# A change to a kernel

A Trainium2 kernel in Tile for eight cores. Each change is traced through the code before it is run; then its result is given, and at the end why.

## The inputs

From the reference program:

~~~python
D_MODEL = 1024
BATCH = 1
SEQ = 256
DEPTH = 1
D_MIX = 2 * D_MODEL
D_SSD = D_MIX // 2
D_SC = D_MIX - D_SSD
SSD_HEADDIM = 64
SSD_HEADS = D_SSD // SSD_HEADDIM
SSD_GROUPS = 4
SSD_HPG = SSD_HEADS // SSD_GROUPS
SSD_STATE = 128
SSD_CONV = 4
D_XBC = D_SSD + 2 * SSD_GROUPS * SSD_STATE
CHUNK = 128
SC_GROUPS = 16
SC_CONV = 3
N_META = 16
META_PAD = CHUNK - N_META
IN_COLS = D_SSD + D_XBC + SSD_HEADS + 3 * D_SC
N_EXPERT_GROUPS = 4
EXPERTS_PER_GROUP = 4
N_EXPERTS = N_EXPERT_GROUPS * EXPERTS_PER_GROUP
TOP_K = 2
D_EXPERT = 512
EPS = 1e-6
kernel_name = "hymba_ssd_shortconv_hier_moe_block"
_drawn_inputs = setup_float32
def setup_float32(seed: int = 0) -> dict:
    key = jax.random.key(0)
    ks = jax.random.split(key, 24)
    f32 = jnp.float32
    nrm = lambda k, shp, s: (jax.random.normal(k, shp, f32) * s)
    dt0 = jnp.exp(jax.random.uniform(ks[6], (DEPTH, SSD_HEADS), f32, np.log(1e-3), np.log(1e-1)))
    return {
        "x": jax.random.normal(ks[0], (BATCH, SEQ, D_MODEL), f32),
        "meta_tokens": nrm(ks[1], (N_META, D_MODEL), 1.0),
        "norm_mix": 1.0 + nrm(ks[2], (DEPTH, D_MODEL), 0.02),
        "w_in": nrm(ks[3], (DEPTH, D_MODEL, IN_COLS), D_MODEL ** -0.5),
        "ssd_conv_w": nrm(ks[4], (DEPTH, SSD_CONV, D_XBC), SSD_CONV ** -0.5),
        "ssd_conv_b": nrm(ks[5], (DEPTH, D_XBC), 0.02),
        "dt_bias": dt0 + jnp.log(-jnp.expm1(-dt0)),
        "A_log": jnp.log(jax.random.uniform(ks[7], (DEPTH, SSD_HEADS), f32, 1.0, 16.0)),
        "D_skip": 1.0 + nrm(ks[8], (DEPTH, SSD_HEADS), 0.1),
        "ssd_norm": 1.0 + nrm(ks[9], (DEPTH, D_SSD), 0.02),
        "sc_conv_w": nrm(ks[10], (DEPTH, SC_CONV, D_SC), SC_CONV ** -0.5),
        "sc_norm": 1.0 + nrm(ks[11], (DEPTH, D_SC), 0.02),
        "w_out": nrm(ks[12], (DEPTH, D_MIX, D_MODEL), D_MIX ** -0.5),
        "norm_ffn": 1.0 + nrm(ks[13], (DEPTH, D_MODEL), 0.02),
        "router_group_w": nrm(ks[14], (DEPTH, D_MODEL, N_EXPERT_GROUPS), D_MODEL ** -0.5),
        "router_group_b": nrm(ks[15], (DEPTH, N_EXPERT_GROUPS), 0.01),
        "router_expert_w": nrm(ks[16], (DEPTH, D_MODEL, N_EXPERTS), D_MODEL ** -0.5),
        "router_expert_b": nrm(ks[17], (DEPTH, N_EXPERTS), 0.01),
        "expert_w_gate": nrm(ks[18], (DEPTH, N_EXPERTS, D_MODEL, D_EXPERT), D_MODEL ** -0.5),
        "expert_w_up": nrm(ks[19], (DEPTH, N_EXPERTS, D_MODEL, D_EXPERT), D_MODEL ** -0.5),
        "expert_w_down": nrm(ks[20], (DEPTH, N_EXPERTS, D_EXPERT, D_MODEL), D_EXPERT ** -0.5),
        "norm_final": 1.0 + nrm(ks[21], (D_MODEL,), 0.02),
    }
def setup_float32(seed=0):
    import zlib
    import numpy as np
    out = dict(_drawn_inputs(seed))
    spreads = {}
    factors = {'ssd_conv_b': 2.734,
     'ssd_norm': 2.791,
     'sc_norm': 4.348,
     'norm_ffn': 3.066,
     'router_group_b': 64.0,
     'router_expert_b': 6.744,
     'norm_final': 7.586}
    for name, (base, spread) in spreads.items():
        noise = np.random.default_rng([zlib.crc32(name.encode()), seed]).standard_normal(out[name].shape)
        drawn = base * np.exp(spread * noise) if base else spread * noise
        out[name] = __import__('jax').numpy.asarray(drawn.astype(out[name].dtype))
    for name, factor in factors.items():
        out[name] = (out[name] * factor).astype(out[name].dtype)
    return out
def setup_inputs():
    return {k: jnp.asarray(v).astype(jnp.bfloat16) for k, v in setup_float32(0).items()}
~~~

## The kernel

This version passes the check below. Parts that the changes do not touch are left out, as marked.

~~~python
import numpy as np
import ml_dtypes
import concourse.bass as bass
from concourse import mybir
F32 = mybir.dt.float32
BF = mybir.dt.bfloat16
I32 = mybir.dt.int32
AF = mybir.ActivationFunctionType
# ... lines 9 to 15 stand in the diff
def _consts():
    p = np.arange(128)
    ident = np.eye(128, dtype=np.float32)
    triu = (p[:, None] <= p[None, :]).astype(np.float32)
    iota1 = np.broadcast_to(np.arange(1, 65, dtype=np.float32), (128, 64))
    kmask = np.zeros((128, 3, 2), np.float32)
    kmask[:16, 0] = 0.125
    kmask[:, 1:] = 0.125
# ... lines 24 to 30 stand in the diff
    iz = np.zeros((128, 64), np.float32)
    iz[np.arange(32), np.arange(32)] = 1.0
    b16 = np.concatenate([ident, striu, ones, lim, sel.reshape(128, 64), iz, iota1], 1)
    return f32, b16.astype(ml_dtypes.bfloat16)
def kernel(tc, ins, outs):
    nc = tc.nc
    V, S, G, T, SP = nc.vector, nc.scalar, nc.gpsimd, nc.tensor, nc.sync
    out = outs[0]
    cf_np, cb_np = _consts()
    cf_dram = nc.inline_tensor(cf_np, name="cf32")
# ... lines 41 to 47 stand in the diff
        _n = [0]
        def ps(shape, dt=F32):
            _n[0] += 1
# ... lines 51 to 56 stand in the diff
        xn = st([128, 2, 1024], BF, "xn")
        mt = st([16, 1024], BF, "mt")
        nm = st([8, 128], BF, "nm")
        cf = st([128, 262], F32, "cf")
# ... lines 61 to 68 left out
        S.dma_start(out=cb[:, 0:128], in_=cb_dram[:, 0:128])
        S.dma_start(out=nm[:], in_=ins["norm_mix"][0].rearrange("(r c) -> r c", c=128))
        S.activation(warm[:], onesf[:, 0:1], AF.Exp)
        for b in range(2):
            SP.dma_start(out=xn[:, b, :], in_=xin[0, b * 128 : b * 128 + 128, :])
        S.dma_start(out=mt[:], in_=ins["meta_tokens"][:, :])
        S.dma_start(out=cf[:], in_=cf_dram[:, :])
        S.dma_start(out=cb[:, 128:704], in_=cb_dram[:, 128:704])
        wz = st([128, 8, 130], BF, "wz")
        wB, wC, wX, wc, wh, wb = (st([128, 8, 128], BF, "w" + c) for c in ("B", "C", "X", "c", "h", "b"))
        def wcol(off, n):
            return w_in[0, :, bass.ds(off, n)].rearrange("(k p) c -> p k c", p=128)
        SP.dma_start(out=wz[:, :, 0:128], in_=wcol(pid * 128, 128))
        SP.dma_start(out=wz[:, :, 128:130], in_=wcol(3072 + pid * 2, 2))
        SP.dma_start(out=wB[:], in_=wcol(2048 + grp * 128, 128))
        SP.dma_start(out=wC[:], in_=wcol(2560 + grp * 128, 128))
        SP.dma_start(out=wX[:], in_=wcol(1024 + pid * 128, 128))
        SP.dma_start(out=wc[:], in_=wcol(4112 + pid * 128, 128))
        SP.dma_start(out=wh[:], in_=wcol(5136 + pid * 128, 128))
        SP.dma_start(out=wb[:], in_=wcol(3088 + pid * 128, 128))
# ... lines 89 to 91 left out
        S.dma_start(out=prow[18:26, :], in_=ins["norm_ffn"][0].rearrange("(r c) -> r c", c=128))
        dtb = st([128, 2], BF, "dtb")
        alog = st([128, 2], BF, "alog")
        dsk = st([128, 2], BF, "dsk")
        gss = st([128, 128], BF, "gss")
        gsc = st([128, 128], BF, "gsc")
        cw, cbias = ins["ssd_conv_w"], ins["ssd_conv_b"]
        G.dma_start(out=dtb[:], in_=bc(ins["dt_bias"][0, bass.ds(pid * 2, 2)], 128))
        G.dma_start(out=alog[:], in_=bc(ins["A_log"][0, bass.ds(pid * 2, 2)], 128))
        for i, off in enumerate((1024 + grp * 128, 1536 + grp * 128, pid * 128)):
            G.dma_start(out=prow[4 * i : 4 * i + 4, :], in_=cw[0, :, bass.ds(off, 128)])
            G.dma_start(out=prow[12 + i : 13 + i, :], in_=cbias[0:1, bass.ds(off, 128)])
        G.dma_start(out=prow[15:18, :], in_=ins["sc_conv_w"][0, :, bass.ds(pid * 128, 128)])
        G.dma_start(out=dsk[:], in_=bc(ins["D_skip"][0, bass.ds(pid * 2, 2)], 128))
        G.dma_start(out=gsc[:], in_=bc(ins["sc_norm"][0, bass.ds(pid * 128, 128)], 128))
        G.dma_start(out=gss[:], in_=bc(ins["ssd_norm"][0, bass.ds(pid * 128, 128)], 128))
        xo = st([32, 1024], BF, "xo")
        wr = st([128, 8, 20], BF, "wr")
        rbias = st([32, 20], BF, "rbias")
        gfin = st([32, 1024], BF, "gfin")
        wo = st([128, 16, 1024], BF, "wo")
        wov = ins["w_out"][0].rearrange("(k p) c -> p k c", p=128)
        stream = []
        def load(o, i):
            ins_ = SP.dma_start(out=o, in_=i).ins
            if len(stream) >= DEPTH:
                tc.add_manual_dep(
                    ins_, stream[-DEPTH],
                    mybir.DependencyInfo(mybir.DependencyClass.Sync, mybir.DependencyReason.DATA),
                    reason="bounded queue of weight loads",
# ... lines 122 to 129 stand in the diff
        SP.dma_start(out=wr[:, :, 0:4], in_=ins["router_group_w"][0].rearrange("(k p) c -> p k c", p=128))
        SP.dma_start(out=wr[:, :, 4:20], in_=ins["router_expert_w"][0].rearrange("(k p) c -> p k c", p=128))
        SP.dma_start(out=rbias[:, 0:4], in_=bc(ins["router_group_b"][0], 32))
        SP.dma_start(out=rbias[:, 4:20], in_=bc(ins["router_expert_b"][0], 32))
        load_wo(0, 8)
        SP.dma_start(out=gfin[:], in_=bc(ins["norm_final"][:], 32))
        wg = st([128, 2, 8, 512], BF, "wg")
        wu = st([128, 2, 8, 512], BF, "wu")
# ... lines 138 to 165 stand in the diff
            V.tensor_copy(gm[:], gmp[:])
            V.scalar_tensor_tensor(
                out=junk2[0:16, :], in0=mt[:], scalar=1.0, in1=mt[:], op0=OP.mult, op1=OP.mult,
                accum_out=ssq[0:16, 0:1],
            )
            S.activation(junk, xn[:, 0, :], AF.Square, accum_out=ssq[:, 1:2])
# ... lines 172 to 174 left out
            for k0 in (0, 2, 4, 6):
                tp = ps([128, 2, 256], BF)
                for b in range(2):
                    for k in range(2):
                        T.transpose(
                            tp[:, k, b * 128 : b * 128 + 128], xn[:, b, (k0 + k) * 128 : (k0 + k) * 128 + 128], ident,
                        )
                for k in range(2):
                    S.activation(uh[:, k0 + k, 16:272], tp[:, k, :], AF.Copy, scale=gm[:, k0 + k : k0 + k + 1])
                for k in range(2):
                    V.scalar_tensor_tensor(
                        out=ul[:, k0 + k, 16:272], in0=tp[:, k, :], scalar=gm[:, k0 + k : k0 + k + 1],
                        in1=uh[:, k0 + k, 16:272], op0=OP.mult, op1=OP.subtract,
                    )
            mp = ps([128, 8, 16], BF)
            for k in range(8):
                T.transpose(mp[:, k, :], mt[:, k * 128 : k * 128 + 128], ident[0:16, 0:16])
            V.tensor_tensor(out=mg[:], in0=mp[:], in1=gm[:, 0:8].unsqueeze(2).to_broadcast([128, 8, 16]), op=OP.mult)
            V.tensor_copy(uh[:, :, 0:16], mg[:])
            V.tensor_tensor(out=ul[:, :, 0:16], in0=mg[:], in1=uh[:, :, 0:16], op=OP.subtract)
            S.activation(junk, xn[:, 1, :], AF.Square, accum_out=ssq[:, 2:3])
            rr = st([128, 3], F32, "rr")
            rh = st([128, 3], F32, "rh")
            V.tensor_scalar(out=ssq[:], in0=ssq[:], scalar1=1.0 / 1024, scalar2=EPS, op0=OP.mult, op1=OP.add)
            G.tensor_tensor(out=rr[:], in0=ssq[:], in1=mhalf[:, 0:3], op=OP.pow)
            G.tensor_scalar(out=rh[:], in0=rr[:], scalar1=0.5, scalar2=None, op0=OP.mult)
            zP = [ps([128, 130]) for _ in range(2)]
            for k in range(8):
                for b in range(2):
                    for i, u in enumerate((uh, ul)):
                        T.matmul(
# ... lines 206 to 208 left out
            dtm = ps([128, 2])
            for k in range(8):
                for i, u in enumerate((uh, ul)):
                    T.matmul(
                        dtm[:], u[:, k, 0:128], wz[:, k, 128:130],
                        start=(k == 0 and i == 0), stop=(k == 7 and i == 1),
# ... lines 215 to 243 stand in the diff
                src = dtm[:] if kt == 0 else zP[kt - 1][:, 128:130]
                V.scalar_tensor_tensor(
# ... lines 246 to 339 stand in the diff
            V.tensor_tensor(out=M[:, :, 384:640], in0=cb2[:].unsqueeze(1).to_broadcast([128, 2, 256]), in1=L[:, :, 384:640], op=OP.mult)
            xtp = ps([128, 3, 128])
            for kt, c0 in enumerate((0, 16, 144)):
# ... lines 343 to 362 stand in the diff
                    for i, u in enumerate((uh, ul)):
                        T.matmul(
# ... lines 365 to 393 stand in the diff
                in1=s4[:].unsqueeze(2).to_broadcast([128, 4, 64]), op=OP.mult,
# ... lines 395 to 411 stand in the diff
                    hp[m // 4][:, m % 4, :], xo[:, m * 128 : m * 128 + 128], iz, start=(m % 4 == 0), stop=False,
                    skip_group_check=True,
                )
            yT = st([128, 16, 64], BF, "yT")
            def wout(k, m, last=False):
                T.matmul(
# ... lines 418 to 428 stand in the diff
            V.tensor_scalar(out=st4[:], in0=st4[:], scalar1=1.0 / 256, scalar2=EPS, op0=OP.mult, op1=OP.add)
            G.tensor_tensor(out=st4[:], in0=st4[:], in1=mhalf[0:32, 0:4], op=OP.pow)
            dg = st([32, 4, 32], F32, "dg")
            V.tensor_tensor(
                out=dg[:], in0=identf[0:32, 0:32].unsqueeze(1).to_broadcast([32, 4, 32]),
                in1=st4[:].unsqueeze(2).to_broadcast([32, 4, 32]), op=OP.mult,
            )
# ... lines 436 to 451 stand in the diff
                in1=rgb[:].unsqueeze(2).to_broadcast([128, 4, 2, 32]), op=OP.mult,
# ... lines 453 to 461 stand in the diff
            for i in range(2):
                sl = slice(4 * i, 4 * i + 4)
                V.tensor_reduce(out=hT[:, sl], in_=hp[i][:].rearrange("p m (s t) -> p m t s", s=2), axis=AX.X, op=OP.add)
                S.activation(hsq[:, sl], hT[:, sl], AF.Square)
                V.tensor_tensor(
                    out=hg[:, sl], in0=hT[:, sl], in1=pc[:, 18 + 4 * i : 22 + 4 * i].unsqueeze(2).to_broadcast([128, 4, 32]),
                    op=OP.mult,
                )
            qp = ps([32, 1])
            lgp = ps([32, 20])
            for m in range(8):
                T.matmul(qp[:], hsq[:, m, :], onesf[:, 0:1], start=(m == 0), stop=(m == 7))
            for m in range(8):
                T.matmul(lgp[:], hg[:, m, :], wrf[:, m, :], start=(m == 0), stop=(m == 7))
# ... lines 476 to 482 stand in the diff
            lg = st([32, 20], F32, "lg")
            V.scalar_tensor_tensor(out=lg[:], in0=lgp[:], scalar=r2[:], in1=rbias[:], op0=OP.mult, op1=OP.add)
            ngm = st([32, 1], F32, "ngm")
            gsum = st([32, 1], F32, "gsum")
# ... lines 487 to 491 left out
            V.tensor_scalar(out=pen[:], in0=lg[:, 0:4], scalar1=ngm[:], scalar2=0.0, op0=OP.add, op1=OP.is_lt)
            S.activation(gex[:], lg[:, 0:4], AF.Exp, bias=ngm[:], accum_out=gsum[:])
            V.scalar_tensor_tensor(
                out=em[:].rearrange("p (g e) -> p g e", e=4), in0=pen[:].unsqueeze(2).to_broadcast([32, 4, 4]),
                scalar=-1e30, in1=lg[:, 4:20].rearrange("p (g e) -> p g e", e=4), op0=OP.mult, op1=OP.add,
# ... lines 497 to 501 left out
            S.activation(s2[:, 0:512], hgn[0][:], AF.Copy, scale=r2[:])
            S.activation(eex[:], em[:], AF.Exp, bias=nm1[:])
            S.activation(s2[:, 512:1024], hgn[1][:], AF.Copy, scale=r2[:])
            esum = st([32, 1], F32, "esum")
            cmb = st([32, 16], F32, "cmb")
# ... lines 507 to 522 stand in the diff
            mskf = msk[:].rearrange("p b e -> p (b e)")
            T.matmul(pos[:], striu, mskf, start=True, stop=False, skip_group_check=True)
            T.matmul(pos[:, 2:4], onesb, msk[:, 0, :], start=False, stop=True, skip_group_check=True)
            posm = st([128, 4], F32, "posm")
            V.scalar_tensor_tensor(out=posm[:], in0=pos[:], scalar=1.0, in1=mskf, op0=OP.add, op1=OP.mult)
            P = st([128, 2, 128], BF, "P")
            Pw = st([128, 2, 128], BF, "Pw")
            for b in range(2):
                for e in range(2):
# ... lines 532 to 549 stand in the diff
            for b in range(2):
                for e in range(2):
                    j = 2 * b + e
                    V.tensor_scalar(
                        out=Pw[:, b, e * 64 : e * 64 + 64], in0=P[:, b, e * 64 : e * 64 + 64], scalar1=selwf[:, j : j + 1],
# ... lines 555 to 557 left out
            def scatter_matrix():
                spp = ps([128, 2, 128], BF)
                for b in range(2):
                    T.transpose(spp[:, b, :], Pw[:, b, :], ident)
                V.tensor_copy(Sc[:], spp[:])
            H = st([128, 2, 4, 64], BF, "H")
            for e in range(2):
                gp = ps([128, 4, 64])
                up = ps([128, 4, 64])
                for w, p in ((wg, gp), (wu, up)):
                    for f in range(4):
                        for m in range(8):
                            T.matmul(
                                p[:, f, :], w[:, e, m, f * 128 : f * 128 + 128], Xg[:, m, e * 64 : e * 64 + 64],
                                start=(m == 0), stop=(m == 7),
                            )
                gt = st([128, 4, 64], F32, f"gt{e}")
                S.activation(gt[:], gp[:], AF.Tanh, scale=0.5)
                V.scalar_tensor_tensor(out=gt[:], in0=gt[:], scalar=1.0, in1=gp[:], op0=OP.add, op1=OP.mult)
                V.tensor_tensor(out=H[:, e], in0=gt[:], in1=up[:], op=OP.mult)
# ... lines 578 to 625 stand in the diff
~~~

## The check

Each version is built for the chip and then run in the instruction-level simulator with its race detector on. The run must end, and the outputs must be finite and agree with the reference within bounds. A version can fail by a data race, a semaphore race, a deadlock, NaN or inf, wrong values, a read of memory that it has not written, or a refusal by the build. The simulator fills memory that was never written with NaN and refuses most reads of bytes that still belong to an earlier tile. Tile gives a tile its slot at its first write; tiles of one tag take their slots in the order in which the code first writes them, while other ready work may be reordered; a deadlock over slots is found when the kernel is built.

## Change 1, to the kernel above

~~~diff
--- before.py
+++ after.py
@@ -9,7 +9,7 @@
 OP = mybir.AluOpType
 AX = mybir.AxisListType
 EPS = 1e-6
-DEPTH = 3
+DEPTH = 4
 def input_shard_spec():
     e = (None, ("core_a", "core_b", "hbm"), None, None)
     return {"expert_w_gate": e, "expert_w_up": e, "expert_w_down": e}
@@ -24,7 +24,7 @@
     f32 = np.concatenate([ident, triu, kmask.reshape(128, 6)], 1)
     striu = (p[:, None] < p[None, :]).astype(np.float32)
     ones = np.ones((128, 128), np.float32)
-    lim = np.where(p[:, None] <= p[None, :], 0.0, -30000.0)
+    lim = np.where(p[:, None] <= p[None, :], 0.0, -1e30)
     sel = np.zeros((128, 2, 32), np.float32)
     for b in range(2):
         sel[p, b, b * 16 + p % 16] = 1.0
@@ -41,7 +41,8 @@
     cb_dram = nc.inline_tensor(cb_np, name="cb16")
     with (
         tc.sbuf_pool(name="sb", bufs=1) as sb,
-        tc.psum_pool(name="pp", bufs=8) as pp,
+        tc.psum_pool(name="pp", bufs=7) as pp,
+        tc.psum_pool(name="pw", bufs=1) as pw,
         nc.allow_non_contiguous_dma(reason="per-core parameter slices"),
         tc.manual_schedule(),
     ):
@@ -51,6 +52,13 @@
             return pp.tile(shape, dt, name=f"ps{_n[0]}", tag="ps")
         def st(shape, dt, name):
             return sb.tile(shape, dt, name=name)
+        wk = st([128, 512], BF, "wk")
+        V.memset(wk[:], 0.0)
+        wkp = pw.tile([128, 512], F32, name="wkp")
+        def keep_warm(n):
+            for _ in range(n):
+                T.matmul(wkp[:], wk[:, 0:128], wk[:], start=True, stop=True)
+        keep_warm(5)
         pid = nc.partition_id([mybir.EngineType.SP, mybir.EngineType.Pool, mybir.EngineType.DVE])
         grp = pid // 2
         xin, w_in = ins["x"], ins["w_in"]
@@ -122,8 +130,8 @@
                 )
             stream.append(ins_.name)
         def load_wo(lo, hi):
-            for k in range(lo, hi, 2):
-                load(wo[:, k : k + 2, :], wov[:, k : k + 2, :])
+            for k in range(lo, hi):
+                load(wo[:, k, :], wov[:, k, :])
         load_wo(8, 16)
         for b in range(2):
             SP.dma_start(out=xo[b * 16 : b * 16 + 16, :], in_=xin[0, bass.ds(pid * 16 + b * 128, 16), :])
@@ -138,28 +146,29 @@
         wd = st([128, 2, 4, 1024], BF, "wd")
         for e in range(2):
             for w, nme in ((wg, "expert_w_gate"), (wu, "expert_w_up")):
-                for k in range(0, 8, 4):
-                    load(w[:, e, k : k + 4], ins[nme][0, e].rearrange("(k p) c -> p k c", p=128)[:, k : k + 4])
-        for k in range(0, 4, 2):
+                for k in range(0, 8, 2):
+                    load(w[:, e, k : k + 2], ins[nme][0, e].rearrange("(k p) c -> p k c", p=128)[:, k : k + 2])
+        for k in range(4):
             for e in range(2):
-                load(wd[:, e, k : k + 2], ins["expert_w_down"][0, e].rearrange("(k p) c -> p k c", p=128)[:, k : k + 2])
+                load(wd[:, e, k], ins["expert_w_down"][0, e, k * 128 : k * 128 + 128, :])
         identf, triu, iota1 = cf[:, 0:128], cf[:, 128:256], cb[:, 640:704]
         kmask = cf[:, 256:262].rearrange("p (a b) -> p a b", b=2)
         ident, striu, onesb, lim = cb[:, 0:128], cb[:, 128:256], cb[:, 256:384], cb[:, 384:512]
         selb, iz = cb[:, 512:576], cb[0:32, 576:640]
         r0 = st([32, 8, 128], F32, "r0")
         r1 = st([32, 8, 129], F32, "r1")
-        U = st([128, 2, 1040], BF, "U")
-        r3 = st([128, 2, 1024], BF, "r3")
-        r4 = st([128, 2, 1026], BF, "r4")
+        U = st([128, 2, 1024], BF, "U")
+        cw_all = st([128, 2, 16], BF, "cw_all")
+        r3 = [st([128, 2, 512], BF, f"r3{c}") for c in range(2)]
+        r4 = st([128, 2, 1024], BF, "r4")
         with tc.collective(
             replica_groups=[list(range(8))],
-            shared_outs=[r0[:], r1[:], U[:], r3[:], r4[:]],
-            sems=5,
+            shared_outs=[r0[:], r1[:], U[:], cw_all[:], r3[0][:], r3[1][:], r4[:]],
+            sems=7,
         ) as cc:
             sems = cc.sems
-            s3 = st([128, 2, 1024], BF, "s3")
-            junk, junk2 = s3[:, 0, :], s3[:, 1, :]
+            junk = st([128, 1024], BF, "junk")
+            junk2 = junk
             gmp = ps([128, 8], BF)
             T.transpose(gmp[:], nm[:], ident[0:8, 0:8])
             gm = st([128, 8], F32, "gm")
@@ -215,29 +224,54 @@
                     )
             pcp = ps([128, 26], BF)
             T.transpose(pcp[:], prow[:], ident[0:26, 0:26])
+            rbp = ps([128, 272])
+            T.matmul(rbp[:, 0:16], rr[:, 0:1].to_broadcast([128, 128]), identf[:, 0:16], start=True, stop=True)
+            for b in range(2):
+                T.matmul(
+                    rbp[:, 16 + b * 128 : 144 + b * 128], rr[:, 1 + b : 2 + b].to_broadcast([128, 128]), identf,
+                    start=True, stop=True,
+                )
             pc = st([128, 26], F32, "pc")
             V.tensor_copy(pc[:], pcp[:])
             taps = [[pc[:, 4 * i + j : 4 * i + j + 1] for j in range(4)] for i in range(3)]
             cbi = [pc[:, 12 + i : 13 + i] for i in range(3)]
             sct = [pc[:, 15 + j : 16 + j] for j in range(3)]
-            def proj(w, n0=0):
+            def proj(w):
                 p = ps([128, 272])
                 for k in range(8):
                     for i, u in enumerate((uh, ul)):
-                        T.matmul(
-                            p[:, n0:272], w[:, k, :], u[:, k, n0:272],
-                            start=(k == 0 and i == 0), stop=(k == 7 and i == 1),
-                        )
+                        T.matmul(p[:], w[:, k, :], u[:, k, :], start=(k == 0 and i == 0), stop=(k == 7 and i == 1))
                 return p
             v = [st([128, 275], F32, f"v{i}") for i in range(3)]
             for i in range(3):
                 V.memset(v[i][:, 0:3], 0.0)
+            acc = [st([128, 272], F32, f"acc{i}") for i in range(3)]
+            th = [st([128, 272], F32, f"th{i}") for i in range(3)]
+            xbc = [st([128, 272], F32, f"xbc{i}") for i in range(3)]
+            B2, C2, X2 = xbc
+            rb = st([128, 272], F32, "rb")
+            rb2 = st([128, 272], F32, "rb2")
+            def conv_scale(i, p):
+                V.tensor_tensor(out=v[i][:, 3:275], in0=p[:], in1=rb[:], op=OP.mult)
+            def conv_first(i):
+                V.tensor_scalar(out=acc[i][:], in0=v[i][:, 3:275], scalar1=taps[i][3], scalar2=cbi[i], op0=OP.mult, op1=OP.add)
+            def conv_tap(i, j):
+                V.scalar_tensor_tensor(
+                    out=acc[i][:], in0=v[i][:, j : j + 272], scalar=taps[i][j], in1=acc[i][:], op0=OP.mult, op1=OP.add,
+                )
+            def conv_tanh(i):
+                S.activation(th[i][:], acc[i][:], AF.Tanh, scale=0.5)
+            def silu2(i):
+                V.scalar_tensor_tensor(out=xbc[i][:], in0=th[i][:], scalar=1.0, in1=acc[i][:], op0=OP.add, op1=OP.mult)
             dtv = st([128, 3, 2], F32, "dtv")
             negA = st([128, 2], F32, "negA")
             sp1 = st([128, 3, 2], F32, "sp1")
             sp2 = st([128, 3, 2], F32, "sp2")
             dtk = st([128, 3, 2], F32, "dtk")
             dA = st([128, 3, 2], F32, "dA")
+            zt = st([128, 2, 128], F32, "zt")
+            zs = st([128, 2, 128], F32, "zs")
+            sz = st([128, 2, 128], F32, "sz")
             S.activation(negA[:], alog[:], AF.Exp)
             V.tensor_scalar(out=negA[:], in0=negA[:], scalar1=-8.0, scalar2=None, op0=OP.mult)
             for kt in range(3):
@@ -246,94 +280,85 @@
                     out=dtv[:, kt, :], in0=src, scalar=rr[:, kt : kt + 1], in1=dtb[:], op0=OP.mult, op1=OP.add,
                 )
             V.scalar_tensor_tensor(out=sp1[:], in0=dtv[:], scalar=-1.0, in1=dtv[:], op0=OP.mult, op1=OP.min)
-            zt = st([128, 2, 128], F32, "zt")
-            zs = st([128, 2, 128], F32, "zs")
-            sz = st([128, 2, 128], F32, "sz")
             S.activation(sp1[:], sp1[:], AF.Exp)
+            S.activation(rb[:], rbp[:], AF.Copy)
             for b in range(2):
                 S.activation(zt[:, b, :], zP[b][:, 0:128], AF.Tanh, scale=rh[:, 1 + b : 2 + b])
             S.activation(sp2[:], sp1[:], AF.Ln, bias=1.0)
             for b in range(2):
                 S.activation(zs[:, b, :], zP[b][:, 0:128], AF.Copy, scale=rh[:, 1 + b : 2 + b])
             S.activation(warm[:], onesf[:, 0:1], AF.Exp)
-            V.scalar_tensor_tensor(out=dtk[:], in0=dtv[:], scalar=0.0, in1=sp2[:], op0=OP.max, op1=OP.add)
-            V.tensor_tensor(out=dtk[:], in0=dtk[:], in1=kmask, op=OP.mult)
-            V.tensor_tensor(out=dA[:], in0=dtk[:], in1=negA[:].unsqueeze(1).to_broadcast([128, 3, 2]), op=OP.mult)
+            G.tensor_tensor(out=rb2[:], in0=rb[:], in1=rb[:], op=OP.mult)
             G.tensor_tensor(out=sz[:], in0=zt[:], in1=zs[:], op=OP.mult)
             G.tensor_tensor(out=sz[:], in0=sz[:], in1=zs[:], op=OP.add)
+            D2 = st([128, 2], F32, "D2")
+            G.tensor_scalar(out=D2[:], in0=dsk[:], scalar1=0.5, scalar2=None, op0=OP.mult)
             pB = proj(wB)
-            rbp = ps([128, 272])
-            T.matmul(rbp[:, 0:16], rr[:, 0:1].to_broadcast([128, 128]), identf[:, 0:16], start=True, stop=True)
-            for b in range(2):
-                T.matmul(
-                    rbp[:, 16 + b * 128 : 144 + b * 128], rr[:, 1 + b : 2 + b].to_broadcast([128, 128]), identf,
-                    start=True, stop=True,
-                )
-            rb = st([128, 272], F32, "rb")
-            rb2 = st([128, 272], F32, "rb2")
-            S.activation(rb[:], rbp[:], AF.Copy)
-            G.tensor_tensor(out=rb2[:], in0=rb[:], in1=rb[:], op=OP.mult)
-            acc = [st([128, 272], F32, f"acc{i}") for i in range(3)]
-            th = [st([128, 272], F32, f"th{i}") for i in range(3)]
-            xbc = [st([128, 272], F32, f"xbc{i}") for i in range(3)]
-            def conv(i, p):
-                V.tensor_tensor(out=v[i][:, 3:275], in0=p[:], in1=rb[:], op=OP.mult)
-                V.tensor_scalar(out=acc[i][:], in0=v[i][:, 3:275], scalar1=taps[i][3], scalar2=cbi[i], op0=OP.mult, op1=OP.add)
-                for j in (2, 1, 0):
-                    V.scalar_tensor_tensor(
-                        out=acc[i][:], in0=v[i][:, j : j + 272], scalar=taps[i][j], in1=acc[i][:], op0=OP.mult, op1=OP.add,
-                    )
-                S.activation(th[i][:], acc[i][:], AF.Tanh, scale=0.5)
-            def silu2(i):
-                V.scalar_tensor_tensor(out=xbc[i][:], in0=th[i][:], scalar=1.0, in1=acc[i][:], op0=OP.add, op1=OP.mult)
-            B2, C2, X2 = xbc
-            vc = st([128, 272], F32, "vc")
-            conv(0, pB)
             pC = proj(wC)
-            pcc = proj(wc)
+            conv_scale(0, pB)
+            V.scalar_tensor_tensor(out=dtk[:], in0=dtv[:], scalar=0.0, in1=sp2[:], op0=OP.max, op1=OP.add)
+            conv_first(0)
+            V.tensor_tensor(out=dtk[:], in0=dtk[:], in1=kmask, op=OP.mult)
+            conv_tap(0, 2)
+            V.tensor_tensor(out=dA[:], in0=dtk[:], in1=negA[:].unsqueeze(1).to_broadcast([128, 3, 2]), op=OP.mult)
+            conv_tap(0, 1)
+            conv_tap(0, 0)
+            conv_tanh(0)
             cs = ps([128, 12])
             dA6 = dA[:].rearrange("p a b -> p (a b)")
             T.matmul(cs[:, 0:6], triu, dA6, start=True, stop=True)
             T.matmul(cs[:, 6:12], onesf[:], dA6, start=True, stop=True)
             ar = ps([128, 2, 256])
-            for h in range(2):
-                for kt in (1, 2):
-                    T.matmul(
-                        ar[:, h, (kt - 1) * 128 : kt * 128], dA[:, kt, h : h + 1].to_broadcast([128, 128]), triu,
-                        start=True, stop=True,
-                    )
-            csb = st([128, 12], F32, "csb")
+            ard = ps([128, 2, 256])
+            for dst in (ar, ard):
+                for h in range(2):
+                    for kt in (1, 2):
+                        sl = slice((kt - 1) * 128, kt * 128)
+                        T.matmul(
+                            dst[:, h, sl], dA[:, kt, h : h + 1].to_broadcast([128, 128]), triu,
+                            start=True, stop=(dst is ar),
+                        )
+                        if dst is ard:
+                            T.matmul(dst[:, h, sl], ident, lim, start=False, stop=True)
+            pX = proj(wX)
+            ncs = st([128, 12], F32, "ncs")
             dd = st([128, 3, 2], F32, "dd")
             de = st([128, 2], F32, "de")
-            V.tensor_copy(csb[:], cs[:])
-            V.tensor_tensor(out=dd[:].rearrange("p a b -> p (a b)"), in0=csb[:, 6:12], in1=csb[:, 0:6], op=OP.subtract)
-            V.tensor_tensor(out=de[:], in0=dd[:, 0, :], in1=csb[:, 8:10], op=OP.add)
+            conv_scale(1, pC)
+            V.tensor_scalar(out=ncs[:], in0=cs[:], scalar1=-1.0, scalar2=None, op0=OP.mult)
+            conv_first(1)
+            V.tensor_tensor(out=dd[:].rearrange("p a b -> p (a b)"), in0=ncs[:, 0:6], in1=ncs[:, 6:12], op=OP.subtract)
+            conv_tap(1, 2)
+            V.tensor_tensor(out=de[:], in0=dd[:, 0, :], in1=ncs[:, 8:10], op=OP.subtract)
+            conv_tap(1, 1)
             silu2(0)
-            conv(1, pC)
+            conv_tap(1, 0)
             L = st([128, 2, 640], F32, "L")
-            Ld = st([128, 2, 256], F32, "Ld")
-            for h in range(2):
-                for kt in (1, 2):
-                    V.scalar_tensor_tensor(
-                        out=Ld[:, h, (kt - 1) * 128 : kt * 128], in0=ar[:, h, (kt - 1) * 128 : kt * 128],
-                        scalar=csb[:, 2 * kt + h : 2 * kt + h + 1], in1=lim, op0=OP.subtract, op1=OP.min,
-                    )
-            pX = proj(wX)
-            phh = proj(wh)
-            silu2(1)
-            V.tensor_tensor(out=vc[:], in0=pcc[:], in1=rb2[:], op=OP.mult)
-            for h in range(2):
+            def decay(h):
+                S.activation(L[:, h, 0:128], ard[:, h, 0:128], AF.Exp, bias=ncs[:, 2 + h : 3 + h])
                 S.activation(L[:, h, 128:256], ar[:, h, 128:256], AF.Exp, bias=dd[:, 1, h : h + 1])
+                S.activation(L[:, h, 256:384], ard[:, h, 128:256], AF.Exp, bias=ncs[:, 4 + h : 5 + h])
                 S.activation(L[:, h, 384:512], ar[:, h, 0:128], AF.Exp, bias=dd[:, 0, h : h + 1])
                 S.activation(L[:, h, 512:640], ar[:, h, 128:256], AF.Exp, bias=de[:, h : h + 1])
-            S.activation(L[:, :, 0:128], Ld[:, :, 0:128], AF.Exp)
-            S.activation(L[:, :, 256:384], Ld[:, :, 128:256], AF.Exp)
-            conv(2, pX)
+            decay(0)
+            conv_tanh(1)
+            pcc = proj(wc)
+            vc = st([128, 272], F32, "vc")
+            conv_scale(2, pX)
+            conv_first(2)
+            silu2(1)
+            conv_tap(2, 2)
+            V.tensor_tensor(out=vc[:], in0=pcc[:], in1=rb2[:], op=OP.mult)
+            conv_tap(2, 1)
+            conv_tap(2, 0)
+            decay(1)
+            conv_tanh(2)
             cb1 = ps([128, 384])
             cb2 = ps([128, 256])
             T.matmul(cb1[:, 0:256], B2[:, 16:144], C2[:, 16:272], start=True, stop=True)
             T.matmul(cb1[:, 256:384], B2[:, 144:272], C2[:, 144:272], start=True, stop=True)
             T.matmul(cb2[:], B2[:, 0:128], C2[:, 16:272], start=True, stop=True)
+            phh = proj(wh)
             M = st([128, 2, 640], F32, "M")
             V.tensor_tensor(out=M[:, :, 0:384], in0=cb1[:].unsqueeze(1).to_broadcast([128, 2, 384]), in1=L[:, :, 0:384], op=OP.mult)
             silu2(2)
@@ -343,20 +368,11 @@
                 T.transpose(xtp[:, kt, :], X2[:, c0 : c0 + 128], identf)
             xdt = st([128, 3, 128], F32, "xdt")
             xD = st([128, 2, 128], F32, "xD")
-            D2 = st([128, 2], F32, "D2")
-            G.tensor_scalar(out=D2[:], in0=dsk[:], scalar1=0.5, scalar2=None, op0=OP.mult)
-            for h in range(2):
-                hs = slice(h * 64, h * 64 + 64)
-                for kt in range(3):
-                    S.activation(xdt[:, kt, hs], xtp[:, kt, hs], AF.Copy, scale=dtk[:, kt, h : h + 1])
             for h in range(2):
                 hs = slice(h * 64, h * 64 + 64)
                 S.activation(xD[:, :, hs], xtp[:, 1:3, hs], AF.Copy, scale=D2[:, h : h + 1])
-            V.tensor_tensor(out=vc[:], in0=vc[:], in1=phh[:], op=OP.mult)
-            sv = st([128, 256], F32, "sv")
-            S.activation(sv[:], vc[:, 16:272], AF.Copy, scale=sct[2])
-            for j in (1, 0):
-                V.scalar_tensor_tensor(out=sv[:], in0=vc[:, 14 + j : 270 + j], scalar=sct[j], in1=sv[:], op0=OP.mult, op1=OP.add)
+                for kt in range(3):
+                    S.activation(xdt[:, kt, hs], xtp[:, kt, hs], AF.Copy, scale=dtk[:, kt, h : h + 1])
             bP = ps([128, 2, 128])
             for b in range(2):
                 for k in range(8):
@@ -365,29 +381,44 @@
                             bP[:, b, :], u[:, k, 16 + b * 128 : 144 + b * 128], wb[:, k, :],
                             start=(k == 0 and i == 0), stop=(k == 7 and i == 1),
                         )
-            svp = ps([128, 2, 128])
-            for b in range(2):
-                T.transpose(svp[:, b, :], sv[:, b * 128 : b * 128 + 128], identf)
+            V.tensor_tensor(out=vc[:], in0=vc[:], in1=phh[:], op=OP.mult)
+            sv = st([128, 256], F32, "sv")
+            V.tensor_scalar(out=sv[:], in0=vc[:, 16:272], scalar1=sct[2], scalar2=None, op0=OP.mult)
+            for j in (1, 0):
+                V.scalar_tensor_tensor(out=sv[:], in0=vc[:, 14 + j : 270 + j], scalar=sct[j], in1=sv[:], op0=OP.mult, op1=OP.add)
+            bs = st([128, 2, 128], F32, "bs")
+            for b in range(2):
+                S.activation(bs[:, b, :], bP[:, b, :], AF.Copy, scale=rr[:, 1 + b : 2 + b])
             yp = ps([128, 2, 128])
+            for qt in range(2):
+                T.matmul(yp[:, qt, :], identf, xD[:, qt, :], start=(qt == 0), stop=False, skip_group_check=True)
             for h in range(2):
-                for qt, blks in enumerate((((384, 0), (0, 1)), ((512, 0), (128, 1), (256, 2)))):
+                for qt, blks in enumerate((((0, 1), (384, 0)), ((128, 1), (256, 2), (512, 0)))):
                     for i, (o, kt) in enumerate(blks):
                         T.matmul(
                             yp[:, qt, h * 64 : h * 64 + 64], M[:, h, o : o + 128], xdt[:, kt, h * 64 : h * 64 + 64],
-                            start=(i == 0), stop=(i == len(blks) - 1),
+                            start=False, stop=(i == len(blks) - 1), skip_group_check=True,
                         )
-            bs = st([128, 2, 128], F32, "bs")
-            for b in range(2):
-                S.activation(bs[:, b, :], bP[:, b, :], AF.Copy, scale=rr[:, 1 + b : 2 + b])
+            svp = ps([128, 2, 128])
+            for b in range(2):
+                T.transpose(svp[:, b, :], sv[:, b * 128 : b * 128 + 128], identf)
+            y1 = st([128, 2, 128], F32, "y1")
+            s1 = st([128, 2, 129], F32, "s1")
+            V.tensor_tensor(out=y1[:], in0=yp[:], in1=sz[:], op=OP.mult)
+            for b in range(2):
+                S.activation(junk[:, 0:128], y1[:, b, :], AF.Square, accum_out=s1[:, b, 128:129])
+            V.tensor_tensor(out=s1[:, :, 0:128], in0=y1[:], in1=gss[:].unsqueeze(1).to_broadcast([128, 2, 128]), op=OP.mult)
+            n1 = cc.remote_dma_broadcast_einops(r1[:], s1[:], remote_sem=sems[1], rearrange="R (S a) b f -> S (b a) R f", sizes={"a": 16})
+            cc.wait_inc(sems[1], n1, acquire=[r1[:]])
             ysc = st([128, 2, 128], F32, "ysc")
+            ysq = st([128, 256], F32, "ysq")
+            s4 = st([128, 4], F32, "s4")
+            s0 = st([128, 2, 128], F32, "s0")
             V.tensor_tensor(out=ysc[:], in0=svp[:], in1=bs[:], op=OP.mult)
-            s4 = st([128, 4], F32, "s4")
-            ysq = st([128, 256], F32, "ysq")
             S.activation(ysq[:], ysc[:].rearrange("p b c -> p (b c)"), AF.Square)
             V.tensor_reduce(out=s4[:], in_=ysq[:].rearrange("p (g c) -> p g c", c=64), axis=AX.X, op=OP.add)
-            s0 = st([128, 2, 128], F32, "s0")
+            V.tensor_scalar(out=s4[:], in0=s4[:], scalar1=1.0 / 64, scalar2=EPS, op0=OP.mult, op1=OP.add)
             V.tensor_tensor(out=ysc[:], in0=ysc[:], in1=gsc[:].unsqueeze(1).to_broadcast([128, 2, 128]), op=OP.mult)
-            V.tensor_scalar(out=s4[:], in0=s4[:], scalar1=1.0 / 64, scalar2=EPS, op0=OP.mult, op1=OP.add)
             G.tensor_tensor(out=s4[:], in0=s4[:], in1=mhalf[:, 0:4], op=OP.pow)
             V.tensor_tensor(
                 out=s0[:].rearrange("p b (g c) -> p (b g) c", c=64), in0=ysc[:].rearrange("p b (g c) -> p (b g) c", c=64),
@@ -395,17 +426,10 @@
             )
             n0 = cc.remote_dma_broadcast_einops(r0[:], s0[:], remote_sem=sems[0], rearrange="R (S a) b f -> S (b a) R f", sizes={"a": 16})
             cc.wait_inc(sems[0], n0, acquire=[r0[:]])
-            y1 = st([128, 2, 128], F32, "y1")
-            s1 = st([128, 2, 129], F32, "s1")
-            V.tensor_tensor(out=y1[:], in0=yp[:], in1=xD[:], op=OP.add)
-            V.tensor_tensor(out=y1[:], in0=y1[:], in1=sz[:], op=OP.mult)
-            for b in range(2):
-                S.activation(junk[:, 0:128], y1[:, b, :], AF.Square, accum_out=s1[:, b, 128:129])
-            V.tensor_tensor(out=s1[:, :, 0:128], in0=y1[:], in1=gss[:].unsqueeze(1).to_broadcast([128, 2, 128]), op=OP.mult)
-            n1 = cc.remote_dma_broadcast_einops(r1[:], s1[:], remote_sem=sems[1], rearrange="R (S a) b f -> S (b a) R f", sizes={"a": 16})
-            cc.wait_inc(sems[1], n1, acquire=[r1[:]])
             wrf = st([128, 8, 20], F32, "wrf")
             V.tensor_copy(wrf[:], wr[:])
+            gf32 = gfin
+            V.tensor_scalar(out=gf32[:], in0=gfin[:], scalar1=32.0, scalar2=None, op0=OP.mult)
             hp = [ps([128, 4, 64]) for _ in range(2)]
             for m in range(8):
                 T.matmul(
@@ -418,11 +442,7 @@
                     hp[m // 4][:, m % 4, :], wo[:, k, m * 128 : m * 128 + 128], yT[:, k, :],
                     start=False, stop=last, skip_group_check=True,
                 )
-            scp = ps([128, 8, 32])
-            for r in range(8):
-                T.transpose(scp[:, r, :], r0[:, r, :], identf[0:32, 0:32])
-            S.activation(yT[:, 8:16, 0:32], scp[:], AF.Copy)
-            V.tensor_tensor(out=yT[:, 8:16, 32:64], in0=scp[:], in1=yT[:, 8:16, 0:32], op=OP.subtract)
+            keep_warm(10)
             st4 = st([32, 4], F32, "st4")
             r1v = r1[:].rearrange("p (g e) f -> p g e f", e=2)
             V.tensor_tensor(out=st4[:], in0=r1v[:, :, 0, 128], in1=r1v[:, :, 1, 128], op=OP.add)
@@ -436,16 +456,14 @@
             sdp = ps([128, 8, 32])
             for r in range(8):
                 T.transpose(sdp[:, r, :], r1[:, r, 0:128], identf[0:32, 0:32])
-            for k in range(8, 12):
-                for m in range(8):
-                    wout(k, m)
+            keep_warm(4)
             rgp = ps([128, 4, 32])
             T.matmul(rgp[:], onesf[0:32, :], dg[:].rearrange("p g t -> p (g t)"), start=True, stop=True)
-            for k in range(12, 16):
-                for m in range(8):
-                    wout(k, m)
             rgb = st([128, 4, 32], F32, "rgb")
             S.activation(rgb[:], rgp[:], AF.Copy)
+            scp = ps([128, 8, 32])
+            for r in range(8):
+                T.transpose(scp[:, r, :], r0[:, r, :], identf[0:32, 0:32])
             yn = st([128, 8, 32], F32, "yn")
             V.tensor_tensor(
                 out=yn[:].rearrange("p (g e) t -> p g e t", e=2), in0=sdp[:].rearrange("p (g e) t -> p g e t", e=2),
@@ -453,9 +471,14 @@
             )
             S.activation(yT[:, 0:8, 0:32], yn[:], AF.Copy)
             V.tensor_tensor(out=yT[:, 0:8, 32:64], in0=yn[:], in1=yT[:, 0:8, 0:32], op=OP.subtract)
+            S.activation(yT[:, 8:16, 0:32], scp[:], AF.Copy)
+            V.tensor_tensor(out=yT[:, 8:16, 32:64], in0=scp[:], in1=yT[:, 8:16, 0:32], op=OP.subtract)
+            for k in range(8):
+                for m in range(8):
+                    wout(k, m)
             for m in range(8):
-                for k in range(8):
-                    wout(k, m, k == 7 and m % 4 == 3)
+                for k in range(8, 16):
+                    wout(k, m, k == 15 and m % 4 == 3)
             hT = st([128, 8, 32], F32, "hT")
             hg = st([128, 8, 32], F32, "hg")
             hsq = st([128, 8, 32], F32, "hsq")
@@ -476,7 +499,8 @@
             r2 = st([32, 1], F32, "r2")
             V.tensor_scalar(out=r2[:], in0=qp[:], scalar1=1.0 / 1024, scalar2=EPS, op0=OP.mult, op1=OP.add)
             G.tensor_tensor(out=r2[:], in0=r2[:], in1=mhalf[0:32, 0:1], op=OP.pow)
-            s2 = st([32, 1040], BF, "s2")
+            s2 = st([32, 1024], BF, "s2")
+            s2w = st([32, 16], BF, "s2w")
             hgn = [ps([32, 512]) for _ in range(2)]
             for m in range(8):
                 T.transpose(hgn[m // 4][:, (m % 4) * 128 : (m % 4) * 128 + 128], hg[:, m, :], identf)
@@ -507,16 +531,19 @@
             V.scalar_tensor_tensor(out=cmb[:], in0=em[:], scalar=t8[:, 1:2], in1=eex[:], op0=OP.is_ge, op1=OP.mult, accum_out=esum[:])
             V.tensor_tensor(out=esum[:], in0=esum[:], in1=gsum[:], op=OP.mult)
             V.reciprocal(esum[:], esum[:])
-            V.tensor_scalar(out=s2[:, 1024:1040], in0=cmb[:], scalar1=esum[:], scalar2=None, op0=OP.mult)
+            V.tensor_scalar(out=s2w[:], in0=cmb[:], scalar1=esum[:], scalar2=None, op0=OP.mult)
             n2 = cc.remote_dma_broadcast_einops(U[:], s2[:], remote_sem=sems[2], repeat="R (b a) f -> S (R a) b f", sizes={"a": 16})
             cc.wait_inc(sems[2], n2, acquire=[U[:]])
+            n5 = cc.remote_dma_broadcast_einops(cw_all[:], s2w[:], remote_sem=sems[5], repeat="R (b a) f -> S (R a) b f", sizes={"a": 16})
+            cc.wait_inc(sems[5], n5, acquire=[cw_all[:]])
             hn = st([32, 1024], BF, "hn")
             for i in range(2):
                 hnp = ps([32, 512])
                 for m in range(4):
                     T.transpose(hnp[:, m * 128 : m * 128 + 128], hT[:, 4 * i + m, :], identf)
                 S.activation(hn[:, i * 512 : i * 512 + 512], hnp[:], AF.Copy)
-            sel = U[:, :, bass.ds(pid * 2 + 1024, 2)]
+            keep_warm(6)
+            sel = cw_all[:, :, bass.ds(pid * 2, 2)]
             msk = st([128, 2, 2], BF, "msk")
             V.tensor_scalar(out=msk[:], in0=sel, scalar1=0.0, scalar2=None, op0=OP.is_gt)
             pos = ps([128, 4])
@@ -532,18 +559,18 @@
                     j = 2 * b + e
                     V.tensor_scalar(out=P[:, b, e * 64 : e * 64 + 64], in0=iota1, scalar1=posm[:, j : j + 1], scalar2=None, op0=OP.is_equal)
             Xg = st([128, 8, 128], BF, "Xg")
-            for i in range(2):
-                xp = ps([128, 4, 128])
-                for m in range(4):
+            for i in range(4):
+                xp = ps([128, 2, 128])
+                for m in range(2):
                     for b in range(2):
                         T.matmul(
-                            xp[:, m, :], U[:, b, (4 * i + m) * 128 : (4 * i + m) * 128 + 128], P[:, b, :],
+                            xp[:, m, :], U[:, b, (2 * i + m) * 128 : (2 * i + m) * 128 + 128], P[:, b, :],
                             start=(b == 0), stop=(b == 1),
                         )
-                if i == 0:
-                    S.activation(Xg[:, 0:4, :], xp[:], AF.Copy)
+                if i % 2 == 0:
+                    S.activation(Xg[:, 2 * i : 2 * i + 2, :], xp[:], AF.Copy)
                 else:
-                    V.tensor_copy(Xg[:, 4:8, :], xp[:])
+                    V.tensor_copy(Xg[:, 2 * i : 2 * i + 2, :], xp[:])
             selw = st([128, 2, 2], F32, "selw")
             V.tensor_scalar(out=selw[:], in0=sel, scalar1=0.5, scalar2=None, op0=OP.mult)
             selwf = selw[:].rearrange("p b e -> p (b e)")
@@ -578,48 +605,55 @@
                 if e == 0:
                     scatter_matrix()
             Y = st([128, 1024], BF, "Y")
-            ypp = [ps([128, 512]) for _ in range(2)]
-            for c in range(2):
+            for c in range(4):
+                yq = ps([128, 256])
                 for f in range(4):
                     for e in range(2):
                         T.matmul(
-                            ypp[c][e * 64 : e * 64 + 64, :], H[:, e, f, :], wd[:, e, f, c * 512 : c * 512 + 512],
+                            yq[e * 64 : e * 64 + 64, :], H[:, e, f, :], wd[:, e, f, c * 256 : c * 256 + 256],
                             start=(f == 0), stop=(f == 3),
                         )
-                if c == 0:
-                    S.activation(Y[:, 0:512], ypp[c][:], AF.Copy)
+                if c % 2 == 0:
+                    S.activation(Y[:, c * 256 : c * 256 + 256], yq[:], AF.Copy)
                 else:
-                    V.tensor_copy(Y[:, 512:1024], ypp[c][:])
+                    V.tensor_copy(Y[:, c * 256 : c * 256 + 256], yq[:])
+            fp = [ps([32, 512]) for _ in range(2)]
+            for c in range(2):
+                T.matmul(fp[c][:], ident[0:32, 0:32], hn[:, c * 512 : c * 512 + 512], start=True, stop=False)
+            s3c = [st([128, 2, 512], BF, f"s3{c}") for c in range(2)]
             for c in range(2):
                 for b in range(2):
                     op_ = ps([128, 512])
                     T.matmul(op_[:], Sc[:, b, :], Y[:, c * 512 : c * 512 + 512], start=True, stop=True)
                     if b == 0:
-                        S.activation(s3[:, b, c * 512 : c * 512 + 512], op_[:], AF.Copy)
+                        S.activation(s3c[c][:, b, :], op_[:], AF.Copy)
                     else:
-                        V.tensor_copy(s3[:, b, c * 512 : c * 512 + 512], op_[:])
-            n3 = cc.remote_dma_broadcast_einops(r3[:], s3[:], remote_sem=sems[3], rearrange="R (S a) b f -> S (R a) b f", sizes={"a": 16})
-            cc.wait_inc(sems[3], n3, acquire=[r3[:]])
-            s4o = st([32, 1026], BF, "s4o")
+                        V.tensor_copy(s3c[c][:, b, :], op_[:])
+            for c in range(2):
+                n3 = cc.remote_dma_broadcast_einops(
+                    r3[c][:], s3c[c][:], remote_sem=sems[(3, 6)[c]], rearrange="R (S a) b f -> S (R a) b f", sizes={"a": 16}
+                )
+                cc.wait_inc(sems[(3, 6)[c]], n3, acquire=[r3[c][:]])
+            keep_warm(8)
             fsq = st([32, 2], F32, "fsq")
-            fp = [ps([32, 512]) for _ in range(2)]
+            ft = xo
             for c in range(2):
-                T.matmul(fp[c][:], ident[0:32, 0:32], hn[:, c * 512 : c * 512 + 512], start=True, stop=False)
                 for b in range(2):
-                    T.matmul(fp[c][:], selb[:, b * 32 : b * 32 + 32], r3[:, b, c * 512 : c * 512 + 512], start=False, stop=(b == 1))
+                    T.matmul(fp[c][:], selb[:, b * 32 : b * 32 + 32], r3[c][:, b, :], start=False, stop=(b == 1))
+            def sq(c):
                 S.activation(junk[0:32, 0:512], fp[c][:], AF.Square, accum_out=fsq[:, c : c + 1])
-                V.tensor_tensor(out=s4o[:, c * 512 : c * 512 + 512], in0=fp[c][:], in1=gfin[:, c * 512 : c * 512 + 512], op=OP.mult)
+            def scaled(c):
+                V.tensor_tensor(out=ft[:, c * 512 : c * 512 + 512], in0=fp[c][:], in1=gf32[:, c * 512 : c * 512 + 512], op=OP.mult)
+            sq(0)
+            scaled(1)
+            sq(1)
+            scaled(0)
             fr = st([32, 1], F32, "fr")
-            V.tensor_tensor(out=fr[:], in0=fsq[:, 0:1], in1=fsq[:, 1:2], op=OP.add)
-            V.tensor_scalar(out=fr[:], in0=fr[:], scalar1=1.0 / 1024, scalar2=EPS, op0=OP.mult, op1=OP.add)
+            V.tensor_scalar(out=fr[:], in0=fsq[:, 0:1], scalar1=fsq[:, 1:2], scalar2=1024.0 * EPS, op0=OP.add, op1=OP.add)
             G.tensor_tensor(out=fr[:], in0=fr[:], in1=mhalf[0:32, 0:1], op=OP.pow)
-            V.tensor_copy(s4o[:, 1024:1025], fr[:])
-            V.tensor_tensor(out=s4o[:, 1025:1026], in0=fr[:], in1=s4o[:, 1024:1025], op=OP.subtract)
+            s4o = s2
+            V.tensor_scalar(out=s4o[:], in0=ft[:], scalar1=fr[:], scalar2=None, op0=OP.mult)
             n4 = cc.remote_dma_broadcast_einops(r4[:], s4o[:], remote_sem=sems[4], repeat="R (b a) f -> S (R a) b f", sizes={"a": 16})
             cc.wait_inc(sems[4], n4, acquire=[r4[:]])
-            fo = xn
-            fr4 = st([128, 2, 1], F32, "fr4")
-            V.tensor_tensor(out=fr4[:], in0=r4[:, :, 1024:1025], in1=r4[:, :, 1025:1026], op=OP.add)
-            for b in range(2):
-                V.tensor_scalar(out=fo[:, b, :], in0=r4[:, b, 0:1024], scalar1=fr4[:, b, :], scalar2=None, op0=OP.mult)
-                (SP, S)[b].dma_start(out=out[0, b * 128 : b * 128 + 128, :], in_=fo[:, b, :])
+            for b in range(2):
+                (SP, S)[b].dma_start(out=out[0, b * 128 : b * 128 + 128, :], in_=r4[:, b, :])
~~~

### Trace

1. Hunks in order.
 - `DEPTH` goes 3→4, and `lim` goes -30000→-1e30.
 - Pool `pp` goes 8→7 buffers; a new pool `pw` has 1. New: `wk`, `wkp`, `keep_warm`.
 - The weight loads are cut in half.
 - `U` shrinks to 1024 columns. `cw_all` is added, `r3` becomes two tiles, `r4` is [128,2,1024], `sems=7`. `junk` becomes a tile of its own, with `junk2` as an alias.
 - `rbp` moves up. `conv` is cut into steps, and `proj` loses `n0`.
 - `csb`/`Ld` give way to `ncs` and the PSUM tile `ard`; `decay(h)` is added.
 - `xD` is folded into `yp`. r1 is sent before r0, and `gfin` is scaled by 32.
 - `yT` and `wout` are reordered, and `s2w` is added.
 - `Xg` and `Y` are built in quarters. `fp` opens early, `s3c` has two halves, and `ft=xo`, `s4o=s2`. The output leaves directly from `r4`.

2. `keep_warm`. `V.memset(wk[:], 0.0)` writes all 512 columns before the first `T.matmul(wkp[:], wk[:, 0:128], wk[:], start=True, stop=True)`. The moving operand is 128×512, and the fp32 output is 2048 bytes, one bank. Pools: 7+1 = 8 banks, all that exist. Nothing reads `wkp`, and its writers are all on the tensor engine, whose matmuls complete in program order per the Trainium skill's PSUM page. No other tile lives in that bank.

3. Do 7 slots of tag `ps` deadlock? Live tiles are counted in code order.
 - Early: `zP`×2, `dtm`, `pcp`, `rbp` = 5. The readers of all five stand before `pB = proj(wB)`.
 - `pB`, `pC`; `conv_scale(0, pB)` stands before `cs`. Then `pC, cs, ar, ard, pX` = 5, or 6 with `pB` if its reader lags.
 - `conv_scale(1, pC)` and the `ncs` read follow. At `pcc`: `ar, ard, pX, pcc` = 4. After `decay(1)`: `cb1, cb2, phh, xtp, bP` = 5.
 - Then `yp, svp`; then `hp`×2, `sdp`, `rgp`, `scp` = 5.
 - The end: `fp`×2 held, `op_`×4 = 6, each `op_` with a reader right after it.

 No tile needs a slot whose release stands later in the code than itself, so the count never closes a cycle.

4. Do `S` and `V` wait on each other around the split convolution? `S` runs `conv_tanh(0)`, `decay(0)`, `conv_tanh(1)`, `decay(1)`, `conv_tanh(2)`. `decay(0)` needs `ncs`, `dd`, `de`, which `V` computes before it; `silu2(0)` needs `conv_tanh(0)`, listed before. `silu2(1)` follows `conv_tanh(1)`, and `silu2(2)` follows `conv_tanh(2)`. Every producer is earlier in the text, which leaves no cycle.

5. Decay values. `ncs = -cs`, so `dd = ncs[0:6]-ncs[6:12]` = total minus cumsum, as before; `de = dd[0]-ncs[8:10]` = dd[0] plus the total of kt=1, as before. `ard` gets the broadcast cumsum, then `T.matmul(dst[:, h, sl], ident, lim, start=False, stop=True)` adds lim[p,q]. With h=0, kt=1 the slice is 0:128; the last trip, h=1, kt=2, is 128:256. Does the next `start=True` in the bank harm an earlier slice? It clears bits and not data, per the PSUM page, and the earlier pair is finished, since both its matmuls are adjacent. The mixed fp32 and bf16 inputs both accumulate in fp32. The bias columns `2+h` and `4+h` are 2·kt+h for kt=1, 2. For p≤q the exponent is cumsum(q)−cumsum(p); elsewhere it is about -1e30, whose exp is 0. The value is finite in bf16, and 0·(-1e30) makes no NaN.

6. `yp` as one accumulation. The first identity matmul has `start=(qt == 0)`: it clears the bank's bits and sets columns 0–127. The qt=1 matmul has start False, finds its bits clear and overwrites. All M matmuls then add. identf.T@xD is xD, so `y1 = yp*sz` equals the old (yp+xD)·sz. For qt=1, (128,1), (256,2), (512,0) is the same set as before. `V` reads one PSUM operand here.

7. `hp` and `wout`. The `xo` matmuls open each bank at m%4==0. Then k=0..7 over all m, and k=8..15 with `k == 15 and m % 4 == 3` as the last: 16 trips per m, complete. `yT[:, 0:8]` comes from `sdp` and `yT[:, 8:16]` from `scp`; both are written before the first `wout`.

8. Exchanges. The semaphore indices used are 0 to 6, each by one send and one wait: r0:0, r1:1, U:2, r3:3 and 6, r4:4, cw_all:5. Every core sends before it waits, in the same order, so reversing r0 and r1 cannot block. `s2w` is [32,16], with (b a)=32, a=16, giving [128,2,16], which is `cw_all`. `sel` ends at 2·7+2 = 16, inside it. Every address of `U` that is read, up to 8·128 = 1024, is within its new width.

9. `s4o = s2`: could the overwrite hit bytes that broadcast 2 still reads? The write needs `fr`, then `fsq`, then `fp` with `r3` from all eight cores. Each peer sends `s3c` only after `Xg`, made from `U` after its `cc.wait_inc(sems[2], n2, acquire=[U[:]])`. So this core's s2 has landed everywhere before the overwrite; the chain through both `r3` waits closes it. `ft = xo` overwrites bytes last read by the `hp` matmuls, whose sum leads to `ft`.

10. The final scale. `fr` = (sum + 1024·EPS)^-0.5 is 1/32 of the old factor, and `gf32` is 32·gfin, exact in bf16 and done once in place. The product is the same, with one extra bf16 rounding in `ft` but none of the old multiply after `r4`. `sq(0)` and `scaled(1)` run on different banks; `sq(1)` and `scaled(0)` then meet a bank the other engine has read, and Tile serializes same-bank pairs of two engines.

11. Quarters. `xp` i=3 takes U columns 768..1023 and writes Xg 6:8. `yq` c=3 takes wd 768:1024. The two e groups sit on partitions 0–63 and 64–127, so the starts clear different quadrants. `fp` opens with `start=True, stop=False`, and nothing else is in its bank until the selb matmuls close it.

12. Is `junk` legal? It was an access pattern of `s3`; now it is a tile, passed bare in `S.activation(junk, xn[:, 0, :], ...)`, while other calls index with `[:]`. Whether the builder takes a bare tile is not shown by the printed lines. This stays open as the one build question. The reads and writes of `junk` themselves are only scratch.

13. Space: removed `s3` 4096, `Ld` 2048, `s4o` 2052, `U` 64 bytes per partition; added `wk` 1024, `junk` 2048, `s3c` 4096, `cw_all` 64. It shrinks. The loads: `wd[:, e, k]` and the source rows are both [128,1024], and expert pairs k=0,2,4,6 cover all 8.

14. The output DMA reads `r4` after `cc.wait_inc(sems[4], n4, acquire=[r4[:]])`, with the same row layout as before.

15. Weighing: no certain fault was found. The riskiest new access is the rewrite of `s2` as `s4o`, closed by the wait on `r3` that follows every peer's wait on `U`. The remaining doubt is the bare `junk` operand, then the bf16 rounding of `ft`. The forecast is a pass.

Verdict before the run: it passes the check (chance of passing: 77 in 100).

### Result

The version passed the check.

## Why change 1 passed

A near version was refused by the build:

~~~text
ValueError: Not enough space for pool "sb" with 210.625 kb per partition, max_allocated=0 in MemoryType.SB. There was 207.8740234375 kb per partition left
Pool allocated at kernel.py:51
~~~

From that version to this one:

~~~diff
--- before.py
+++ after.py
@@ -429,5 +429,5 @@
             wrf = st([128, 8, 20], F32, "wrf")
             V.tensor_copy(wrf[:], wr[:])
-            gf32 = st([32, 1024], BF, "gf32")
+            gf32 = gfin
             V.tensor_scalar(out=gf32[:], in0=gfin[:], scalar1=32.0, scalar2=None, op0=OP.mult)
             hp = [ps([128, 4, 64]) for _ in range(2)]
@@ -637,5 +637,5 @@
             keep_warm(8)
             fsq = st([32, 2], F32, "fsq")
-            ft = st([32, 1024], BF, "ft")
+            ft = xo
             for c in range(2):
                 for b in range(2):
@@ -652,5 +652,5 @@
             V.tensor_scalar(out=fr[:], in0=fsq[:, 0:1], scalar1=fsq[:, 1:2], scalar2=1024.0 * EPS, op0=OP.add, op1=OP.add)
             G.tensor_tensor(out=fr[:], in0=fr[:], in1=mhalf[0:32, 0:1], op=OP.pow)
-            s4o = st([32, 1024], BF, "s4o")
+            s4o = s2
             V.tensor_scalar(out=s4o[:], in0=ft[:], scalar1=fr[:], scalar2=None, op0=OP.mult)
             n4 = cc.remote_dma_broadcast_einops(r4[:], s4o[:], remote_sem=sems[4], repeat="R (b a) f -> S (R a) b f", sizes={"a": 16})
~~~

The easiest place to break was space in `sb`. The near version asked for 210.625 kb per partition where 207.874 was left, so the build refused it. It gave `gf32`, `ft` and `s4o` tiles of their own, each [32, 1024] in BF: 2048 bytes, 2 KiB per partition. Without the three, 204.625 remains and 3.249 is spare. Without one, 208.625 still fails; without two, 206.625 would fit (not run). The message gives the limit, and the shapes come from the code.

Reuse is sound only if the old bytes are dead. `gf32 = gfin` multiplies in place; in the printed lines only `scaled` reads it afterwards. `ft = xo` overwrites what the `hp` matmuls read, and `hp` leads through `hT`, `hn` and `fp` to `ft`.

`s4o = s2` is the delicate one, because `s2` is the source of a push to all cores. Its rewrite needs `fr`, hence `fp`, hence `r3` from every core. Each peer's `s3c` comes from `Y`, `H` and `Xg`, whose matmul reads `U`. `cc.wait_inc(sems[2], n2, acquire=[U[:]])` only declares the count and holds no engine; the peer's later reads of `U` wait for it, and every sender's push adds to that count. The reads of `r3` wait for their counts in the same way. So every push of `s2` has landed before the rewrite.

On a chip. No chip run of this version is shown, and a pass in the simulator leaves that open.

The trace in hindsight. The forecast was right. Step 9 decided it: the chain from the reads of `r3` back to each peer's read of `U` makes the rewrite of `s2` safe. Step 10 covers `gf32`. Step 13's "It shrinks" holds. With the items that it omits, 8356 bytes go and 7312 come, 1044 fewer before padding. But it formed no total, so the 3.249 KiB margin, and the fact that at least two of the three reuses were needed, stayed unseen. The pass settles step 12's open doubt: the builder takes the bare `junk` tile. It also settles step 15's doubt over the rounding of `ft` for these inputs. Step 10 calls that rounding extra, but the number of bf16 roundings of the output is unchanged: the old version rounded into `s4o` and again after `r4`, the new one rounds into `ft` and into `s4o`. The slot counts and last readers are taken from the printed lines.

To carry over. When a change saves SBUF by giving a dead tile a second name, trace each last reader of the old bytes to the new write.
